# A change to a kernel

A Trainium2 kernel in raw Bass. Each change is traced through the code before it is run; then its result is given, and at the end why.

## The inputs

From the reference program:

~~~python
D_MODEL = 1024
BATCH = 1
SEQ = 512
DEPTH = 1
DEC_BATCH = 8
DEC_SEQ = 16
PAST_LEN = 256
CHUNK = 64
EPS = 1e-6
ROPE_BASE = 10000.0
RET_HEADS = 8
RET_DK = 64
RET_DV = 64
MLA_HEADS = 8
MLA_NOPE = 64
MLA_ROPE = 32
MLA_V = 64
MLA_Q_RANK = 256
MLA_KV_RANK = 256
Q_BLOCK = 128
RET_QK_W = RET_HEADS * RET_DK
RET_V_W = RET_HEADS * RET_DV
MLA_OUT_W = MLA_HEADS * MLA_V
MIX_W = RET_V_W + MLA_OUT_W
IN_COLS = 2 * RET_QK_W + 2 * RET_V_W + MLA_Q_RANK + MLA_KV_RANK + MLA_ROPE
PEER_HEADS = 8
PEER_N_KEYS = 128
PEER_N_EXPERTS = PEER_N_KEYS * PEER_N_KEYS
PEER_DK = 256
PEER_TOPK = 16
PEER_BLOCK = 256
kernel_name = 'hybrid_retention_mla_peer_stream'
_drawn_inputs = setup_inputs
def setup_inputs(seed: int = 0) -> dict:
    key = jax.random.key(seed)
    ks = jax.random.split(key, 20)
    f32 = jnp.float32
    def nrm(k, shape, scale):
        return jax.random.normal(k, shape, f32) * scale
    def gain(k, shape):
        return 1.0 + 0.02 * jax.random.normal(k, shape, f32)
    return {
        'x_prompt': nrm(ks[0], (BATCH, SEQ, D_MODEL), 1.0),
        'x_sample': nrm(ks[1], (DEC_BATCH, DEC_SEQ, D_MODEL), 1.0),
        'cache_mla_ckv': nrm(ks[2], (DEPTH, DEC_BATCH, PAST_LEN, MLA_KV_RANK), 1.0),
        'cache_mla_krope': nrm(ks[3], (DEPTH, DEC_BATCH, PAST_LEN, MLA_ROPE), 1.0),
        'state_retention': nrm(ks[4], (DEPTH, DEC_BATCH, RET_HEADS, RET_DK, RET_DV), 0.5),
        'ln1_w': gain(ks[5], (DEPTH, D_MODEL)),
        'w_in': nrm(ks[6], (DEPTH, D_MODEL, IN_COLS), D_MODEL ** -0.5),
        'ret_gn_w': gain(ks[7], (DEPTH, RET_V_W)),
        'mla_q_norm_w': gain(ks[8], (DEPTH, MLA_Q_RANK)),
        'mla_w_uq': nrm(ks[9], (DEPTH, MLA_Q_RANK, MLA_HEADS, MLA_NOPE + MLA_ROPE), MLA_Q_RANK ** -0.5),
        'mla_kv_norm_w': gain(ks[10], (DEPTH, MLA_KV_RANK)),
        'mla_w_uk': nrm(ks[11], (DEPTH, MLA_KV_RANK, MLA_HEADS, MLA_NOPE), MLA_KV_RANK ** -0.5),
        'mla_w_uv': nrm(ks[12], (DEPTH, MLA_KV_RANK, MLA_HEADS, MLA_V), MLA_KV_RANK ** -0.5),
        'w_o': nrm(ks[13], (DEPTH, MIX_W, D_MODEL), MIX_W ** -0.5),
        'ln2_w': gain(ks[14], (DEPTH, D_MODEL)),
        'peer_w_q': nrm(ks[15], (DEPTH, D_MODEL, PEER_HEADS * PEER_DK), D_MODEL ** -0.5),
        'peer_sub_keys': nrm(ks[16], (DEPTH, PEER_HEADS, 2, PEER_N_KEYS, PEER_DK // 2), (PEER_DK // 2) ** -0.5),
        'peer_u': nrm(ks[17], (DEPTH, PEER_N_EXPERTS, D_MODEL), D_MODEL ** -0.5),
        'peer_v': nrm(ks[18], (DEPTH, PEER_N_EXPERTS, D_MODEL), PEER_HEADS ** -0.5),
        'lnf_w': gain(ks[19], (D_MODEL,)),
    }
def setup_inputs(seed=0):
    import zlib
    import numpy as np
    out = dict(_drawn_inputs(seed))
    spreads = {}
    factors = {'ret_gn_w': 13.089,
     'mla_q_norm_w': 7.588,
     'mla_kv_norm_w': 2.736,
     'lnf_w': 22.76,
     'ln2_w': 13.378}
    for name, (base, spread) in spreads.items():
        noise = np.random.default_rng([zlib.crc32(name.encode()), seed]).standard_normal(out[name].shape)
        drawn = base * np.exp(spread * noise) if base else spread * noise
        out[name] = jnp.asarray(drawn.astype(out[name].dtype))
    for name, factor in factors.items():
        out[name] = (out[name] * factor).astype(out[name].dtype)
    return out
~~~

## The kernel

This version passes the check below. Parts that the changes do not touch are left out, as marked.

~~~python
from contextlib import ExitStack
import numpy as np
import concourse.bass as bass
from concourse import mybir
F32 = mybir.dt.float32
U32 = mybir.dt.uint32
ALU = mybir.AluOpType
ACT = mybir.ActivationFunctionType
AX_X = mybir.AxisListType.X
P = 128
D_MODEL = 1024
SEQ = 512
# ... lines 13 to 17 left out
HEADS = 8
HD = 64
ROPE = 32
RANK = 256
QD = HD + ROPE
IN_COLS = 4 * HEADS * HD + 2 * RANK + ROPE
PROMPT_TILES = SEQ // P
TILES = PROMPT_TILES + 1
SAMPLE = PROMPT_TILES
KD = D_MODEL // P
# ... lines 28 to 30 left out
HP = 2 * HEADS
PICKS = HEADS * TOPK
PARTS = 2
# ... lines 34 to 39 stand in the diff
SCALE = float(QD) ** -0.5
OFF_Q, OFF_K, OFF_V, OFF_G = 0, 512, 1024, 1536
# ... lines 42 to 47 stand in the diff
    second_part = [("weigh", PARTS * (t - 2) + 1, 0.3)] if t >= 2 else []
    first_part = [("weigh", PARTS * (t - 1), 0.3)] if t >= 1 else []
    return ([("rotate", 0, 2.2), ("turn_qk", 0, 1.8), ("ret_scores", 0, 1.1), ("ret_sums", 0, 1.4)] + states
            + [("ret_norm", 0, 1.4), ("silu", 0, 1.2), ("stats", 0, 0.5), ("latents", 0, 0.6)] + second_part
            + [("turn_c", 0, 0.6), ("q_rope", 0, 0.5), ("q_nope", 0, 1.5), ("q_lat", 0, 1.5), ("q_lat", 1, 0.8)]
            + [("attend", i, attend) for i in range(HEADS + 3)]
# ... lines 54 to 69 stand in the diff
    shares = [share for _, _, share in steps_of(t)]
    total = UNITS - RESERVE - len(EARLY) if t == 1 else UNITS
    upto = [round(total * sum(shares[:i]) / sum(shares)) for i in range(len(shares) + 1)]
    return [after - before for before, after in zip(upto, upto[1:])]
def unit_span(t, step):
    before = (0, len(EARLY))[t] if t < 2 else UNITS * (t - 1) - RESERVE
    before += sum(slot_units(t)[:step])
    return range(before, before + slot_units(t)[step])
def units_left():
    return range(UNITS * SAMPLE - RESERVE, ALL_UNITS)
def weigh_at(number):
    g, at = divmod(number - 1, PART_UNITS)
    return g - 1 if at == 0 and PARTS * SAMPLE <= g <= NGROUPS else None
def weigh_bank(g):
    return 0 if g % 2 == 0 and g < PARTS * SAMPLE else 1
def fill_at(number):
    g, at = divmod(number - LAG // DOTS, PART_UNITS)
    return g - 1 if at == 0 and 1 <= g <= NGROUPS else None
def finish_at(number):
    t, at = divmod(number - V_AFTER + 1, UNITS)
# ... lines 90 to 123 left out
def build(nc, a, out):
    g_sample = [float(np.exp(v * DEC_SEQ)) for v in log_decay()]
    ctx = ExitStack()
    with ctx:
        def sb(name, shape, dt=F32):
# ... lines 129 to 135 stand in the diff
        wblk = sb("wblk", [P, WB, D_MODEL])
        PJ, MIX, R = 0, 3072, 4096
        work = sb("work", [P, R + 8896])
# ... lines 139 to 155 left out
        ln1 = sb("ln1", [P, KD])
# ... lines 157 to 169 left out
        hbuf = sb("hbuf", [P, 2, D_MODEL])
        xn2 = sb("xn2", [P, D_MODEL])
        ybuf = sb("ybuf", [P, D_MODEL])
# ... lines 173 to 178 left out
        rstd1 = sb("rstd1", [P, TILES])
        stat = sb("stat", [P, 64])
        def wv(lo, n, parts=P, dt=None):
            return work[0:parts, lo:lo + n]
# ... lines 183 to 194 stand in the diff
        mix = wv(MIX, D_MODEL)
        qk = wv(R, 1024)
        rtmp = wv(R + 1024, 1024)
        q_t = three(wv(R + 2048, 1024, HD), HEADS)
# ... lines 199 to 242 left out
        F = [ctx.enter_context(nc.psum_tensor(f"F{i}", [P, 512], F32)) for i in range(4)]
        acc = ctx.enter_context(nc.psum_tensor("acc", [P, D_MODEL], F32))
        xps = ctx.enter_context(nc.psum_tensor("xps", [P, D_MODEL], F32))
        def f4(i, parts=P):
# ... lines 247 to 255 stand in the diff
        st_stored = [sem(f"st_stored{i}") for i in range(2)]
        keys_in = [sem(f"keys_in{i}") for i in range(2)]
        values_in = [sem(f"values_in{i}") for i in range(2)]
        outs_done = sem("outs_done")
        new_ckv_out = sem("new_ckv_out")
# ... lines 261 to 266 stand in the diff
        mm_ss, ev_ss, mm_su, ev_su, vm_ok = sem("mm_ss"), sem("ev_ss"), sem("mm_su"), sem("ev_su"), sem("vm_ok")
# ... lines 268 to 278 left out
        wblk_used, sum_ok = sem("wblk_used"), sem("sum_ok")
        ms_2, root_2, x2_ok, tr_x2, ev_x2 = sem("ms_2"), sem("root_2"), sem("x2_ok"), sem("tr_x2"), sem("ev_x2")
        ev_pq, mm_ps, ev_ps = sem("ev_pq"), sem("mm_ps"), sem("ev_ps")
        bd_ok, be_ok, picks_ok = sem("bd_ok"), sem("be_ok"), sem("picks_ok")
# ... lines 283 to 285 left out
        xps_ok, dot_ok, rows_done = sem("xps_ok"), sem("dot_ok"), sem("rows_done")
# ... lines 287 to 304 stand in the diff
            return [(P * j, min(P, nkeys(t) - P * j)) for j in range((nkeys(t) + P - 1) // P)]
# ... lines 306 to 324 stand in the diff
            for dst, name in ((cos32, "cos32"), (sin32, "sin32"), (q_sample, "q_sample")):
                sp.dma_start(dst[:, :, :], a[name]).then_inc(consts_in[1], 16)
            sp.dma_start(w_uq[:, :, :], a["w_uq"].rearrange("(k p) n -> p k n", p=P)).then_inc(small_in, 16)
            sp.dma_start(w_ukt[:, :, :], a["w_ukt"]).then_inc(small_in, 16)
            sp.dma_start(w_uv[:, :, :], a["w_uv"].rearrange("(k p) n -> p k n", p=P)).then_inc(small_in, 16)
            for dst, name in ((ln2, "ln2"), (lnf, "lnf")):
                sp.dma_start(dst[:, :], a[name]).then_inc(gains_in, 16)
            sp.dma_start(subk[:, :, :], a["subk"]).then_inc(gains_in, 16)
            def store_y(t):
                sp.wait_ge(y_done, t + 1)
                dst = out["y_prompt"][P * t:P * t + P, :] if t < SAMPLE else out["y_sample"]
                sp.dma_start(dst, ybuf[:, :]).then_inc(y_out, 16)
            for t in range(TILES):
                if t == SAMPLE:
                    sp.wait_ge(state_ok, SAMPLE)
                    sp.dma_start(out["state_p"], state[:, :, :]).then_inc(outs_done, 16)
                    sp.wait_ge(ev_pv, SAMPLE * HEADS)
# ... lines 342 to 354 left out
                if t < SAMPLE:
                    sp.dma_start(out["ckv_p"][P * t:P * t + P, :], ckv[:, t, :]).then_inc(outs_done, 16)
# ... lines 357 to 359 left out
                dst = out["kr_p"][P * t:P * t + P, :] if t < SAMPLE else out["kr_s"]
# ... lines 361 to 371 stand in the diff
                if t == SAMPLE:
                    sp.wait_ge(new_ckv_out, 16)
                    for b in range(DEC_BATCH + 2):
                        if b < DEC_BATCH:
                            if b >= 2:
                                sp.wait_ge(mm_sc, SAMPLE * HEADS + b - 1)
# ... lines 378 to 380 left out
                        if b >= 2:
                            c = b - 2
                            if c >= 2:
                                sp.wait_ge(mm_pv, SAMPLE * HEADS + c - 1)
                            s = values_in[c % 2]
                            sp.dma_start(ca[c % 2], a["cache"][c].rearrange("(k p) c -> p k c", p=P)
                                         ).then_inc(s, 16)
# ... lines 388 to 402 stand in the diff
            store_y(SAMPLE)
            sp.wait_ge(y_out, 16 * TILES)
            sp.wait_ge(outs_done, 16 * (1 + SAMPLE + TILES))
            for i in range(2):
# ... lines 407 to 423 stand in the diff
                    pool.wait_ge(picks_ok, n // PART_PICKS + 1)
# ... lines 425 to 438 left out
            for n in range(TILES * PICKS + PART_PICKS + LAG):
                if n < TILES * PICKS:
                    gather_u(n)
                if n >= PART_PICKS + LAG:
                    gather_v(n - PART_PICKS - LAG)
# ... lines 444 to 472 stand in the diff
                        last = tr(dst[:, i, :], qk[:, HD * (4 * g + i):HD * (4 * g + i + 1)], ident[:, :])
# ... lines 474 to 554 left out
            def scores(t, u):
# ... lines 556 to 561 left out
                dst = F[u % 2]
# ... lines 563 to 616 left out
            def w_o(t, i):
# ... lines 618 to 624 stand in the diff
                                  start=(k == 0), stop=(k == KD - 1), skip_group_check=True)
                    last.then_inc(wblk_used, 1)
# ... lines 627 to 633 left out
            def query(t, i):
# ... lines 635 to 638 left out
                if t >= 1 and i == 2:
                    pe.wait_ge(ev_w, PARTS * (t - 1) + 1)
# ... lines 641 to 647 stand in the diff
                                  start=(k == 0), stop=(k == KD - 1))
                    last.then_inc(wblk_used, 1)
            def key_scores(t, g):
# ... lines 651 to 653 left out
                if g >= 2:
                    pe.wait_ge(ev_ps, 4 * t + g - 1)
                for i in range(4):
                    hp = 4 * g + i
                    last = mm(f4(1 + g % 2)[:, i, :], pq_t[:, hp, :], subk[:, hp, :], start=True, stop=True)
# ... lines 659 to 664 stand in the diff
            def weigh(g):
                pe.wait_ge(wgt_ok, g + 1)
                if g >= PARTS * SAMPLE - 1:
                    pe.wait_ge(idx_ok, 2 * TILES)
# ... lines 669 to 673 left out
                tr(F[weigh_bank(g)][:, 0:P], wgt2, ident[:, :]).then_inc(tr_w, 1)
            def first_sum(t):
                if t >= 1:
                    pe.wait_ge(y_done, t)
                else:
                    pe.wait_ge(ev_in, NIN)
# ... lines 680 to 683 left out
            def add_row(q):
# ... lines 685 to 690 left out
                at = 512 * (i % 4) + ROPE * (i // 4)
                for c in range(2):
                    last = mm(acc[ROPE * (i % 4):ROPE * (i % 4) + ROPE, 512 * c:512 * c + 512],
                              spread_w[:, at:at + ROPE], vrow[q % V_SLOTS][:, 512 * c:512 * c + 512],
                              start=False, stop=False, skip_group_check=True)
                last.then_inc(rows_done, 1)
            def unit(number):
# ... lines 698 to 706 stand in the diff
                for number, (step, i, _) in enumerate(steps_of(t)):
# ... lines 708 to 738 left out
                    elif step == "query":
                        if i < HEADS:
# ... lines 741 to 746 stand in the diff
                        turn_idx(t)
# ... lines 748 to 753 left out
        def _(act):
            copy = nc.scalar.copy
            def token_roots(first, last):
                act.wait_ge(xs_in[first], 16 * (last - first))
                for t in range(first, last):
                    if t >= 1:
                        act.wait_ge(sq_done, t)
                    nc.scalar.activation(sq_junk, xs[t], ACT.Square, accum_out=ssq1[:, t:t + 1]
                                         ).then_inc(sq_done, 1)
                act.wait_ge(ms1, 1 + (first > 0))
# ... lines 764 to 785 stand in the diff
                    copy(dst, f4(g, HD)).then_inc(ev_qk, 1)
                nc.scalar.activation(sgm, pj[:, OFF_G:OFF_G + 512], ACT.Exp, scale=-1.0).then_inc(eg_ok, 1)
            def spread_copy(t, dst, g, src):
# ... lines 789 to 792 left out
            def turn_c(t):
# ... lines 794 to 797 left out
                copy(rt, F[3][0:ROPE, 0:P]).then_inc(ev_c, 1)
# ... lines 799 to 802 left out
            def q_lat(t, k):
                if k == 0:
                    for g, bank in ((0, 3), (1, 0)):
                        act.wait_ge(tr_pe, 2 * t + g + 1)
                        spread_copy(t, qpe_t, g, f4(bank, ROPE)).then_inc(ev_pe, 1)
# ... lines 808 to 830 left out
            def copy_values(t, u):
                act.wait_ge(mm_pv, t * HEADS + u + 1)
                src = F[3][:, 0:256].rearrange("p (k n) -> p k n", k=2)
                if t < SAMPLE:
                    copy(olat[:, :, u, :], src).then_inc(ev_pv, 1)
# ... lines 836 to 840 left out
            def values_up(t):
                act.wait_ge(mm_mo, t + 1)
                copy(mix[:, 512:1024], F[0][:, :]).then_inc(ev_mo, 1)
# ... lines 844 to 847 left out
            def turn_x2(t):
                for g in range(2):
# ... lines 850 to 856 stand in the diff
                copy(sc[:, 4 * g:4 * g + 4, :], f4(1 + g % 2)).then_inc(ev_ps, 1)
            def exp_gates(t, part):
                act.wait_ge(bd_ok, PARTS * t + part + 1)
# ... lines 860 to 868 left out
            def fill(g):
                act.wait_ge(ev_w, g + 1)
                if g == 0:
                    act.wait_ge(spread_zero, 1)
                else:
                    act.wait_ge(rows_done, PAIRS * g)
                for half in range(2):
                    part = slice(HD * half, HD * half + HD)
                    dst = spread_w[part, :].rearrange("p (j x) -> p j x", j=4)[:, :, half:512:34]
                    last = copy(dst, pair_w[part, :].rearrange("p (j m) -> p j m", j=4))
                last.then_inc(spread_ok, 1)
            def finish(t):
# ... lines 881 to 883 left out
                nc.scalar.activation(ybuf[:, :], acc[:, :], ACT.Square, accum_out=stat[:, 36:37]).then_inc(sq_f, 1)
                act.wait_ge(ms_f, t + 1)
                nc.scalar.activation(stat[:, 38:39], stat[:, 37:38], ACT.Sqrt).then_inc(root_f, 1)
            def unit(number):
                if fill_at(number) is not None:
                    fill(fill_at(number))
# ... lines 890 to 899 stand in the diff
                for number, (step, i, _) in enumerate(steps_of(t)):
# ... lines 901 to 927 left out
                        nc.scalar.activation(stat[:, 31:32], stat[:, 30:31], ACT.Sqrt).then_inc(root_2, 1)
# ... lines 929 to 940 stand in the diff
                        weigh(i)
# ... lines 942 to 947 left out
        def _(dve):
# ... lines 949 to 958 left out
            def rotate(dst, src, tmp, cos, sin, heads, half):
# ... lines 960 to 963 left out
                v.tensor_tensor(d[:, :, 0, :], s[:, :, 0, :], c, ALU.mult)
                v.tensor_tensor(m[:, :, 0, :], s[:, :, 1, :], sn, ALU.mult)
                v.tensor_tensor(d[:, :, 1, :], s[:, :, 1, :], c, ALU.mult)
# ... lines 967 to 994 stand in the diff
                kd = k_sample if t == SAMPLE else k_prompt
                v.tensor_tensor(three(kdec, HEADS), three(qk[:, 512:1024], HEADS), row(kd[:, :], HD), ALU.mult
                                ).then_inc(kd_ok, 1)
            def ret_scores(t):
                if t == SAMPLE:
                    dve.wait_ge(dmask_in, 16)
                for g in range(2):
                    dve.wait_ge(mm_s, 2 * t + g + 1)
                    v.tensor_tensor(s_td[g], f4(g), dmask[:, 4 * g:4 * g + 4, :], ALU.mult).then_inc(ev_s, 1)
            def sample_state(h):
# ... lines 1005 to 1010 left out
                v.tensor_tensor(ost[0], f8(h % 2), row(q_sample[:, h, :], HD), ALU.mult).then_inc(ev_ss, 1)
# ... lines 1012 to 1016 left out
                v.scalar_tensor_tensor(st_out[h % 2].rearrange("p b e -> p (b e)"),
                                       st_in[h % 2].rearrange("p b e -> p (b e)"), g_sample[h],
                                       F[3][0:HD, :], ALU.mult, ALU.add).then_inc(ev_su, 1)
# ... lines 1020 to 1043 left out
            def silu(t):
# ... lines 1045 to 1054 left out
                v.tensor_tensor(mix[:, 0:512], ret_o, sgm, ALU.mult).then_inc(y_ok, 1)
# ... lines 1056 to 1064 left out
            def latents(t):
# ... lines 1066 to 1070 left out
                v.scalar_tensor_tensor(kv, pj[:, OFF_CKV:OFF_CKV + RANK], stat[:, 19:20], kvw[:, :],
                                       ALU.mult, ALU.mult).then_inc(c_ok, 1)
                rotate(kpe, pj[:, OFF_KPE:OFF_KPE + ROPE], ktmp, cos32[:, t, :], sin32[:, t, :], 1, ROPE // 2
                       ).then_inc(kpe_ok, 1)
            def maxima(t, u):
# ... lines 1076 to 1083 left out
                v.tensor_scalar(stat[:, 24 + u % 2:25 + u % 2], stat[:, 20 + u % 2:21 + u % 2], -SCALE, None,
                                ALU.mult).then_inc(nm_ok, 1)
            def normalise(t, u):
# ... lines 1087 to 1089 left out
                link(v.reciprocal(stat[:, 28 + u % 2:29 + u % 2], stat[:, 26 + u % 2:27 + u % 2]))
                v.tensor_scalar(prob[u % 2][:, 0:nk], prob[u % 2][:, 0:nk], stat[:, 28 + u % 2:29 + u % 2], None,
# ... lines 1092 to 1098 stand in the diff
                link(v.tensor_tensor_reduce(xn2[:, :], h, h, 1.0, 0.0, ALU.mult, ALU.add, stat[:, 30:31]))
                v.tensor_scalar(stat[:, 30:31], stat[:, 30:31], 1.0 / D_MODEL, EPS, ALU.mult, ALU.add
                                ).then_inc(ms_2, 1)
            def norm2(t):
# ... lines 1103 to 1106 left out
                v.scalar_tensor_tensor(xn2[:, :], hbuf[:, t % 2, :], stat[:, 31:32], ln2[:, :],
                                       ALU.mult, ALU.mult).then_inc(x2_ok, 1)
# ... lines 1109 to 1128 left out
            def pairs(part):
# ... lines 1130 to 1133 left out
            def places(t, part):
# ... lines 1135 to 1147 left out
            def gates(t, part):
# ... lines 1149 to 1159 left out
            def best(i):
                top16(range(2 * i, 2 * i + 2), lambda i: candf[:, i % PART, :], bv, bj)
            def turn_idx(t):
                dve.wait_ge(tr_idx, t + 1)
                for half in range(2):
                    part = slice(HD * half, HD * half + HD)
                    src = F[1][part, 0:2 * P].rearrange("p (h j x) -> p h j x", h=PARTS, j=4)[:, :, :, half:ROPE:2]
                    dst = pair_idx[part, t % 2, :].rearrange("p (h m j) -> p h j m", h=PARTS, j=4)
                    v.tensor_copy(dst, src).then_inc(idx_ok, 1)
# ... lines 1169 to 1176 left out
            def first_dot(t):
                if t >= 1:
                    dve.wait_ge(dot_ok, PICKS * t)
                else:
                    dve.wait_ge(ev_in, NIN)
                v.tensor_copy(xps[:, :], xn2[:, :]).then_inc(xps_ok, 1)
# ... lines 1183 to 1188 left out
            def finish(t):
# ... lines 1190 to 1194 left out
                v.scalar_tensor_tensor(ybuf[:, :], acc[:, :], stat[:, 39:40], lnf[:, :],
                                       ALU.mult, ALU.mult).then_inc(y_done, 1)
# ... lines 1197 to 1207 left out
            for t in range(TILES):
# ... lines 1209 to 1216 stand in the diff
                        sample_state(i)
                    elif step == "ret_norm":
# ... lines 1219 to 1234 left out
                    elif step == "residual":
                        residual(t)
# ... lines 1237 to 1242 stand in the diff
                            pairs(0)
                            best(0)
# ... lines 1245 to 1273 left out
def kernel(**inputs):
# ... lines 1275 to 1277 left out
    con = np.ascontiguousarray
# ... lines 1279 to 1281 left out
    x_all = np.concatenate([x["x_prompt"][0], x["x_sample"].reshape(P, D_MODEL)], axis=0)
    cache = x["cache_mla_ckv"][0]
    arrays.update(
# ... lines 1285 to 1291 stand in the diff
        w_ukt=con(x["mla_w_uk"][0].transpose(2, 1, 0)),
        w_uv=con(x["mla_w_uv"][0].reshape(RANK, HEADS * HD)),
        w_o=con(x["w_o"][0]),
# ... lines 1295 to 1320 left out
~~~

## The check

Each version is built for the chip and then run in the instruction-level simulator with its race detector on. The run must end, and the outputs must be finite and agree with the reference within bounds. A version can fail by a data race, a semaphore race, a deadlock, NaN or inf, wrong values, a read of memory that it has not written, or a refusal by the build. The simulator fills memory that was never written with NaN and refuses most reads of bytes that still belong to an earlier tile. The race detector takes semaphore waits and drains, with what follows from them, as order. Queue order serves between TensorE's matmuls and transposes, except in the row-tile case below; on another engine it does not order a compute instruction's write after an earlier compute instruction's read, whatever the distance. It also counts as data races, when nothing orders them, two engines on one PSUM bank and 32-partition quadrant, reads included; two matmuls from different row tiles of one tiling mode into one bank and quadrant; and two Pool instructions in which different Q7 cores both read or both write the same 16 partitions, the cores being counted from each operand's start partition. A wait on an engine's compute instruction covers its earlier compute instructions. Most reads of SBUF or PSUM bytes last written under another tensor's name are refused, padding included.

## Change 1, to the kernel above

~~~diff
--- before.py
+++ after.py
@@ -34,6 +34,8 @@
 PART_PICKS = PICKS // PARTS
 PAIRS = P // 2
 NGROUPS = TILES * PARTS
+PAIRED = (0, 2)
+IN_BLOCKS = 21
 U_SLOTS = 7
 V_SLOTS = 8
 LAG = 16
@@ -42,6 +44,19 @@
 OFF_CQ, OFF_CKV, OFF_KPE = 2048, 2304, 2560
 MASKED = -1e30
 LOWEST = -3.0e38
+def boundary(t):
+    checks = [("keys", 2, 1.7), ("keys", 3, 1.7), ("pairs", 1, 0.5), ("best", 2, 1.4), ("best", 3, 1.4),
+              ("places", 1, 0.4), ("picks", 1, 2.6), ("gates", 1, 0.8)]
+    if t not in PAIRED:
+        return checks
+    cuts = (0, 0, 1, 2, 3, 4, 6, 8, IN_BLOCKS)
+    out = []
+    for i, check in enumerate(checks):
+        out.append(check)
+        out += [("project", b, 0.5) for b in range(cuts[i], cuts[i + 1])]
+    return out
+def block_base(t):
+    return t * (KD + HP) + IN_BLOCKS * sum(s < t for s in PAIRED)
 def steps_of(t):
     attend = (1.2, 1.7, 2.1, 2.5, 2.0)[t]
     states = [("state", i, 0.8) for i in range(HEADS)] if t == SAMPLE else []
@@ -54,16 +69,15 @@
             + [("values_up", 0, 0.9), ("turn_mix", 0, 0.9)]
             + [("w_o", i, 1.5) for i in range(4)]
             + [("residual", 0, 1.5), ("norm2", 0, 1.0)] + first_part + [("turn_x2", 0, 0.9)]
-            + [("query", i, 1.5) for i in range(HEADS + 1)]
-            + [("keys", 2, 1.7), ("keys", 3, 1.7), ("pairs", 1, 0.5), ("best", 2, 1.4), ("best", 3, 1.4), ("places", 1, 0.4),
-               ("picks", 1, 2.6), ("gates", 1, 0.8), ("turn_idx", 0, 0.3)])
+            + [("query", i, 1.5) for i in range(HEADS + 1)] + boundary(t) + [("turn_idx", 0, 0.3)])
 DOTS = 2
 UNITS = PICKS // DOTS
 PART_UNITS = PART_PICKS // DOTS
 V_AFTER = PART_UNITS + LAG // DOTS
 ALL_UNITS = UNITS * TILES + V_AFTER
 RESERVE = 7
-EARLY = (("pairs", 1), ("best", 3), ("places", 1), ("gates", 1))
+EARLY = ((("pairs", 1), ("best", 3), ("places", 1), ("gates", 1))
+         + tuple(("project", b) for b in range(IN_BLOCKS - 9, IN_BLOCKS)))
 def slot_units(t):
     if t == 0:
         return [int((step, i) in EARLY) for step, i, _ in steps_of(t)]
@@ -129,7 +143,7 @@
             return ctx.enter_context(nc.sbuf_tensor(name, shape, dt))
         def sem(name):
             return ctx.enter_context(nc.semaphore(name))
-        proj_d = nc.dram_tensor("proj_d", (TILES, P, IN_COLS), F32, kind="Internal").ap()
+        proj_d = nc.dram_tensor("proj_d", (len(PAIRED), P, IN_COLS), F32, kind="Internal").ap()
         rows = sb("rows", [P, U_SLOTS + V_SLOTS, D_MODEL])
         spread_w = sb("spread_w", [P, PAIRS * ROPE])
         WB = 3
@@ -183,12 +197,13 @@
         def three(ap, k):
             return ap.rearrange("p (k n) -> p k n", k=k)
         flat_rows = rows[:, :, :].rearrange("p s n -> p (s n)")
-        xt = three(flat_rows[:, 0:TILES * D_MODEL], KD)
-        win = [three(flat_rows[:, 5120 + 4096 * i:9216 + 4096 * i], KD) for i in range(2)]
-        win.append(three(spread_w[:, 0:KD * ROPE], KD))
-        stage = three(flat_rows[:, 13312:13312 + 4 * 512], 4)
-        xs = [wv(R, D_MODEL), hbuf[:, 0, :], hbuf[:, 1, :], xn2[:, :], ybuf[:, :]]
-        sq_junk = spread_w[:, D_MODEL:2 * D_MODEL]
+        win = [three(flat_rows[:, 4096 * i:4096 * i + 4096], KD) for i in range(3)]
+        xt = three(flat_rows[:, 12288:13312], KD)
+        win.append(three(flat_rows[:, 13312:13312 + KD * ROPE], KD))
+        sq_junk = flat_rows[:, 13568:13568 + D_MODEL]
+        xs = [wv(R, D_MODEL)] + [flat_rows[:, D_MODEL * i:D_MODEL * i + D_MODEL] for i in range(SAMPLE)]
+        xt_pair = three(wv(R, 2 * D_MODEL), KD)
+        stage = three(wv(R + 2 * D_MODEL, 2 * 512), 2)
         urow = [rows[:, i, :] for i in range(U_SLOTS)]
         vrow = [rows[:, U_SLOTS + i, :] for i in range(V_SLOTS)]
         pj = wv(PJ, IN_COLS)
@@ -247,9 +262,9 @@
             return F[i][0:parts, :].rearrange("p (k n) -> p k n", k=4)
         def f8(i, parts=P):
             return F[i][0:parts, :].rearrange("p (k n) -> p k n", k=8)
-        xt_in, xs_in, consts_in, small_in = (sem("xt0_in"), sem("xt_in")), (sem("xs0_in"), sem("xs_in")), (sem("consts0_in"), sem("consts_in")), sem("small_in")
-        win_in = [sem(f"win_in{i}") for i in range(3)]
-        stored = [sem(f"stored{i}") for i in range(4)]
+        xt_in, xs_in, consts_in, small_in = (sem("xt0_in"), sem("xt_pair_in")), (sem("xs0_in"), sem("xs_in")), (sem("consts0_in"), sem("consts_in")), sem("small_in")
+        win_in = [sem(f"win_in{i}") for i in range(4)]
+        stored = [sem(f"stored{i}") for i in range(2)]
         pj_in, xres_in, wblk_in = sem("pj_in"), sem("xres_in"), [sem(f"wblk_in{i}") for i in range(WB)]
         dmask_in, gains_in = sem("dmask_in"), sem("gains_in")
         st_landed = [sem(f"st_landed{i}") for i in range(2)]
@@ -261,6 +276,7 @@
         y_out = sem("y_out")
         sq_done, ms1, root1, rstd1_ok = sem("sq_done"), sem("ms1"), sem("root1"), sem("rstd1_ok")
         xt_ok, mm_in, ev_in = sem("xt_ok"), sem("mm_in"), sem("ev_in")
+        xt_pair_ok, ev_pj = sem("xt_pair_ok"), sem("ev_pj")
         dve_step, act_step = sem("dve_step"), sem("act_step")
         qk_ok, tr_qk, ev_qk = sem("qk_ok"), sem("tr_qk"), sem("ev_qk")
         mm_s, ev_s, mm_oi, mm_os, mm_up = sem("mm_s"), sem("ev_s"), sem("mm_oi"), sem("mm_os"), sem("mm_up")
@@ -287,18 +303,10 @@
         gel_ok, wgt_ok, tr_w, ev_w, spread_zero, spread_ok = (sem("gel_ok"), sem("wgt_ok"), sem("tr_w"), sem("ev_w"),
                                                               sem("spread_zero"), sem("spread_ok"))
         sq_f, ms_f, root_f, y_done = sem("sq_f"), sem("ms_f"), sem("root_f"), sem("y_done")
-        second = [3, 4, 0, 1, 2, 5]
-        items = [(cb, 0) for cb in range(6)] + [(cb, t) for cb in second for t in range(1, TILES)]
-        loads = [(0, 0), (1, 1), (2, 0), (3, 1), (4, 0), (5, 2), (0, 1), (1, 0), (2, 1)]
-        NIN = len(items)
-        last_beside = [name for name, i, _ in steps_of(0)].index("query") + HEADS - 1
-        halves = 2 * (NIN - 6)
-        def beside_first(step):
-            at = [halves * min(k, last_beside + 1) // (last_beside + 1) for k in (step, step + 1)]
-            return [(6 + m // 2, m % 2) for m in range(at[0], at[1])]
+        loads = [(0, 0), (1, 1), (2, 2), (3, 0), (4, 1), (5, 3)]
+        NIN = len(loads)
         banks = [acc[:, 0:512], acc[:, 512:1024], xps[:, 0:512], xps[:, 512:1024]]
         width = [512] * 5 + [ROPE]
-        stores = [16 * len(range(6 + (i - 6) % 4, NIN, 4)) for i in range(4)]
         def nkeys(t):
             return P * (t + 1) if t < SAMPLE else PAST + DEC_SEQ
         def pieces(t):
@@ -306,19 +314,18 @@
         block = ctx.enter_context(nc.Block())
         @block.sync
         def _(sp):
-            sp.dma_start(xt[:, :, 0:P], a["x_t"][:, :, 0:P]).then_inc(xt_in[0], 16)
+            sp.dma_start(xt, a["x_t"][:, :, 0:P]).then_inc(xt_in[0], 16)
             sp.dma_start(ln1[:, :], a["ln1"]).then_inc(xt_in[0], 16)
             sp.dma_start(xs[0], a["x_all"][0:P, :]).then_inc(xs_in[0], 16)
-            sp.wait_ge(win_in[0], 16 * 2)
+            sp.wait_ge(win_in[1], 16)
             for dst, name in ((cos64, "cos64"), (sin64, "sin64"), (dmask, "d_prompt")):
                 sp.dma_start(dst[:, :, :], a[name]).then_inc(consts_in[0], 16)
             for dst, name in ((k_prompt, "k_prompt"), (ident, "ident")):
                 sp.dma_start(dst[:, :], a[name]).then_inc(consts_in[0], 16)
-            sp.wait_ge(win_in[0], 16 * 3)
-            sp.dma_start(xt[:, :, P:], a["x_t"][:, :, P:]).then_inc(xt_in[1], 16)
+            sp.wait_ge(mm_in, 4)
             for t in range(1, TILES):
                 sp.dma_start(xs[t], a["x_all"][P * t:P * t + P, :]).then_inc(xs_in[1], 16)
-            sp.wait_ge(mm_in, 6)
+            sp.wait_ge(mm_in, NIN)
             for dst, name in ((gnw, "gn"), (q_prompt, "q_prompt"), (qnw, "qn"), (kvw, "kvn"), (s_decay, "s_decay"),
                               (k_sample, "k_sample"), (own, "own"), (count16, "count16")):
                 sp.dma_start(dst[:, :], a[name]).then_inc(consts_in[1], 16)
@@ -361,11 +368,11 @@
                 sp.dma_start(dst, kpe).then_inc(outs_done, 16)
                 if t >= 2:
                     sp.wait_ge(sum_ok, t - 1)
-                else:
-                    sp.wait_ge(sq_done, TILES)
                 sp.dma_start(hbuf[:, t % 2, :], a["x_all"][P * t:P * t + P, :]).then_inc(xres_in, 16)
-                if 1 <= t < SAMPLE:
-                    sp.dma_start(pj, proj_d[t + 1]).then_inc(pj_in, 16)
+                if t - 1 in PAIRED:
+                    for i in range(2):
+                        sp.wait_ge(stored[i], 48 * (t // 2 + 1))
+                    sp.dma_start(pj, proj_d[t // 2]).then_inc(pj_in, 16)
                 if t == SAMPLE - 1:
                     sp.wait_ge(ev_s, 2 * SAMPLE)
                     sp.dma_start(dmask[:, :, :], a["d_sample"]).then_inc(dmask_in, 16)
@@ -388,15 +395,23 @@
                             sp.dma_start(ca_n[c % 2], out["ckv_s"][DEC_SEQ * c:DEC_SEQ * c + DEC_SEQ, :]
                                          ).then_inc(s, 16)
                 for i in range(KD + HP):
-                    n = t * (KD + HP) + i
+                    n = block_base(t) + i
                     if n >= WB:
                         sp.wait_ge(wblk_used, n - WB + 1)
                     src = a["w_o"][P * i:P * i + P, :] if i < KD else a["w_q"][i - KD]
                     sp.dma_start(wblk[:, n % WB, :], src).then_inc(wblk_in[n % WB], 16)
-                if t == 0:
-                    for i in range(4):
-                        sp.wait_ge(stored[i], stores[i])
-                    sp.dma_start(pj, proj_d[1]).then_inc(pj_in, 16)
+                if t in PAIRED:
+                    for b in range(IN_BLOCKS):
+                        n = block_base(t) + KD + HP + b
+                        sp.wait_ge(wblk_used, n - WB + 1)
+                        if b < IN_BLOCKS - 1:
+                            dst, src = wblk[:, n % WB, :], a["w_in"][b // 4, :, D_MODEL * (b % 4):D_MODEL * (b % 4 + 1)]
+                        else:
+                            dst, src = wblk[:, n % WB, 0:KD * ROPE], a["w_in_pe"]
+                        sp.dma_start(dst, src).then_inc(wblk_in[n % WB], 16)
+                        if b == 1:
+                            sp.wait_ge(mm_ps, 4 * (t + 1))
+                            sp.dma_start(xt_pair, a["x_t"][:, :, P * (t + 1):P * (t + 3)]).then_inc(xt_in[1], 16)
                 if t >= 2:
                     store_y(t - 2)
             store_y(SAMPLE - 1)
@@ -407,17 +422,14 @@
                 sp.wait_ge(st_stored[i], 16 * HEADS // 2)
         @block.gpsimd
         def _(pool):
-            for n, (cb, buf) in enumerate(loads):
-                if n >= 2 and buf < 2:
-                    pool.wait_ge(mm_in, n - 1 if n < 6 else 6 + SAMPLE * (n - 5))
-                pool.dma_start(win[buf][:, :, 0:width[cb]],
-                               a["w_in"][:, 512 * cb:512 * cb + width[cb]].rearrange("(k p) n -> p k n", p=P)
-                               ).then_inc(win_in[buf], 16)
+            for cb, buf in loads:
+                if cb in (3, 4):
+                    pool.wait_ge(mm_in, cb - 2)
+                src = a["w_in"][cb] if cb < 5 else a["w_in_pe"]
+                pool.dma_start(win[buf].rearrange("p k n -> p (k n)"), src).then_inc(win_in[buf], 16)
+            nc.gpsimd.memset(spread_w[:, :], 0.0).then_inc(spread_zero, 1)
             pool.wait_ge(mm_in, NIN)
             pool.wait_ge(sq_done, TILES)
-            nc.gpsimd.memset(spread_w[:, :], 0.0).then_inc(spread_zero, 1)
-            for i in range(4):
-                pool.wait_ge(stored[i], stores[i])
             def gather_u(n):
                 t, pick = divmod(n, PICKS)
                 if n % PART_PICKS == 0:
@@ -444,29 +456,42 @@
         @block.tensor
         def _(pe):
             mm, tr = nc.tensor.matmul, nc.tensor.transpose
-            def project_in(n, half):
-                cb, t = items[n]
-                load = cb if n < 6 or cb >= 3 else 6 + cb
-                buf = loads[load][1]
-                if t <= 1 and half == 0:
-                    pe.wait_ge(win_in[buf], 16 * sum(b == buf for _, b in loads[:load + 1]))
-                if half == 0:
-                    pe.wait_ge(xt_ok, KD if t == 0 else 2 * KD)
-                if n >= 4 and half == 0:
-                    pe.wait_ge(ev_in, n - 3)
-                for k in range(KD // 2 * half, KD // 2 * half + KD // 2):
-                    last = mm(banks[n % 4][:, 0:width[cb]], xt[:, k, P * t:P * t + P],
-                              win[buf][:, k, 0:width[cb]], start=(k == 0), stop=(k == KD - 1))
-                if half == 1:
-                    last.then_inc(mm_in, 1)
-            for n in range(6):
-                for half in range(2):
-                    project_in(n, half)
+            def project_first(cb, buf):
+                pe.wait_ge(win_in[buf], 16 * (1 + (cb in (3, 4))))
+                pe.wait_ge(xt_ok, KD)
+                if cb >= 4:
+                    pe.wait_ge(ev_in, cb - 3)
+                for k in range(KD):
+                    last = mm(banks[cb % 4][:, 0:width[cb]], xt[:, k, :], win[buf][:, k, :],
+                              start=(k == 0), stop=(k == KD - 1))
+                last.then_inc(mm_in, 1)
+            for cb, buf in loads:
+                project_first(cb, buf)
             pe.wait_ge(consts_in[0], 16 * 5)
+            def project(t, b):
+                p, cb = t // 2, b // 4
+                n = block_base(t) + KD + HP + b
+                if b == 0:
+                    pe.wait_ge(xt_pair_ok, KD * (p + 1))
+                if b % 4 == 0:
+                    if cb < 2:
+                        pe.wait_ge(ev_ps, 4 * t + 3 + cb)
+                    else:
+                        pe.wait_ge(ev_pj, 12 * p + 2 * (cb - 1))
+                pe.wait_ge(wblk_in[n % WB], 16 * (n // WB + 1))
+                ks = range(2 * (b % 4), 2 * (b % 4) + 2) if cb < 5 else range(KD)
+                for i, k in enumerate(ks):
+                    for tile in range(2):
+                        last = mm(F[2 * (cb % 2) + tile][:, 0:width[cb]], xt_pair[:, k, P * tile:P * tile + P],
+                                  wblk[:, n % WB, width[cb] * i:width[cb] * i + width[cb]],
+                                  start=(k == 0), stop=(k == KD - 1), skip_group_check=True)
+                last.then_inc(wblk_used, 1)
             def turn_qk(t):
                 pe.wait_ge(qk_ok, t + 1)
                 if t >= 1:
                     pe.wait_ge(idx_ok, 2 * t)
+                if t - 1 in PAIRED:
+                    pe.wait_ge(ev_pj, 12 * (t // 2 + 1))
                 for g in range(4):
                     dst = f4(g, HD)
                     for i in range(4):
@@ -618,7 +643,7 @@
                 if i == 0:
                     pe.wait_ge(ev_mix, 2 * (t + 1))
                 for k in (2 * i, 2 * i + 1):
-                    n = t * (KD + HP) + k
+                    n = block_base(t) + k
                     pe.wait_ge(wblk_in[n % WB], 16 * (n // WB + 1))
                     for half, bank in ((0, 3), (1, 0)):
                         last = mm(F[bank][:, :], mix_t[:, k, :], wblk[:, n % WB, 512 * half:512 * half + 512],
@@ -641,7 +666,7 @@
                 if g >= 2 and i % 2 == 0:
                     pe.wait_ge(ev_pq, 4 * t + g - 1)
                 for hp in (2 * i, 2 * i + 1):
-                    n = t * (KD + HP) + KD + hp
+                    n = block_base(t) + KD + hp
                     pe.wait_ge(wblk_in[n % WB], 16 * (n // WB + 1))
                     for k in range(KD):
                         last = mm(f4(bank)[:, hp % 4, :], wblk[:, n % WB, P * k:P * k + P], x2_t[:, k, :],
@@ -659,6 +684,8 @@
                 last.then_inc(mm_ps, 1)
             def turn_idx(t):
                 pe.wait_ge(eidx_f_ok, PARTS * (t + 1))
+                if t in PAIRED:
+                    pe.wait_ge(ev_pj, 12 * (t // 2) + 10)
                 for part in range(PARTS):
                     last = tr(F[1][:, P * part:P * part + P], eidx_f[:, P * part:P * part + P], ident[:, :])
                 last.then_inc(tr_idx, 1)
@@ -698,9 +725,6 @@
                 for n in rows_at(number):
                     add_row(n)
             def run_units(t, step):
-                if t == 0:
-                    for n, half in beside_first(step):
-                        project_in(n, half)
                 for number in unit_span(t, step):
                     unit(number)
             for t in range(TILES):
@@ -741,6 +765,8 @@
                             query(t, i)
                         if i >= 2 and i % 2 == 0:
                             key_scores(t, i // 2 - 1)
+                    elif step == "project":
+                        project(t, i)
                     elif step == "weigh":
                         weigh(i)
                     elif step == "turn_idx":
@@ -764,22 +790,33 @@
                 nc.scalar.activation(rstd1[:, first:last], ssq1[:, first:last], ACT.Sqrt).then_inc(root1, 1)
             token_roots(0, 1)
             act.wait_ge(rstd1_ok, 1)
-            def project_in(n):
-                cb, t = items[n]
-                act.wait_ge(mm_in, n + 1)
-                if n >= 10:
-                    act.wait_ge(stored[n % 4], 16 * ((n - 6) // 4))
-                dst = pj[:, 512 * cb:512 * cb + width[cb]] if t == 0 else stage[:, n % 4, 0:width[cb]]
-                nc.scalar.activation(dst, banks[n % 4][:, 0:width[cb]], ACT.Copy, scale=rstd1[:, t:t + 1]
-                                     ).then_inc(ev_in, 1)
-                if t >= 1:
-                    act.wait_ge(ev_in, n + 1)
-                    act.dma_start(proj_d[t, :, 512 * cb:512 * cb + width[cb]], dst).then_inc(stored[n % 4], 16)
-            for n in range(6):
-                project_in(n)
-            token_roots(1, TILES)
-            act.wait_ge(rstd1_ok, 2)
+            for cb in range(NIN):
+                act.wait_ge(mm_in, cb + 1)
+                nc.scalar.activation(pj[:, 512 * cb:512 * cb + width[cb]], banks[cb % 4][:, 0:width[cb]], ACT.Copy,
+                                     scale=rstd1[:, 0:1]).then_inc(ev_in, 1)
+            def scale_pair(t):
+                act.wait_ge(xt_in[1], 16 * (t // 2 + 1))
+                for k in range(KD):
+                    nc.scalar.activation(xt_pair[:, k, :], xt_pair[:, k, :], ACT.Copy, scale=ln1[:, k:k + 1]
+                                         ).then_inc(xt_pair_ok, 1)
+            def project(t, cb):
+                p, w = t // 2, width[cb]
+                act.wait_ge(wblk_used, block_base(t) + KD + HP + min(4 * cb + 4, IN_BLOCKS))
+                if t == 0 and cb == 0:
+                    act.wait_ge(rstd1_ok, 2)
+                nc.scalar.activation(pj[:, 512 * cb:512 * cb + w], F[2 * (cb % 2)][:, 0:w], ACT.Copy,
+                                     scale=rstd1[:, t + 1:t + 2]).then_inc(ev_pj, 1)
+                if 3 * p + cb // 2 > 0:
+                    act.wait_ge(stored[cb % 2], 16 * (3 * p + cb // 2))
+                nc.scalar.activation(stage[:, cb % 2, 0:w], F[2 * (cb % 2) + 1][:, 0:w], ACT.Copy,
+                                     scale=rstd1[:, t + 2:t + 3]).then_inc(ev_pj, 1)
+                act.wait_ge(ev_pj, 12 * p + 2 * cb + 2)
+                act.dma_start(proj_d[p, :, 512 * cb:512 * cb + w], stage[:, cb % 2, 0:w]
+                              ).then_inc(stored[cb % 2], 16)
             def turn_qk(t):
+                if t - 1 in PAIRED:
+                    for i in range(2):
+                        act.wait_ge(stored[i], 48 * (t // 2 + 1))
                 for g in range(4):
                     act.wait_ge(tr_qk, 4 * t + g + 1)
                     dst = (q_t, q_t, k_t, k_t)[g][:, 4 * (g % 2):4 * (g % 2) + 4, :]
@@ -850,7 +887,9 @@
                     act.wait_ge(tr_x2, 2 * t + g + 1)
                     copy(x2_t[:, 4 * g:4 * g + 4, :], f4(1 + g)).then_inc(ev_x2, 1)
             def copy_queries(t, g):
-                act.wait_ge(wblk_used, t * (KD + HP) + KD + 4 * g + 4)
+                if g == 0:
+                    act.wait_ge(outs_done, 32 * (t + 1))
+                act.wait_ge(wblk_used, block_base(t) + KD + 4 * g + 4)
                 copy(pq_t[:, 4 * g:4 * g + 4, :], f4(3 if g % 2 == 0 else 0)).then_inc(ev_pq, 1)
             def copy_key_scores(t, g):
                 act.wait_ge(mm_ps, 4 * t + g + 1)
@@ -890,10 +929,6 @@
                 if finish_at(number) is not None:
                     finish(finish_at(number))
             def run_units(t, step):
-                if t == 0:
-                    for n, half in beside_first(step):
-                        if half == 1:
-                            project_in(n)
                 for number in unit_span(t, step):
                     unit(number)
             for t in range(TILES):
@@ -929,12 +964,19 @@
                     elif step == "turn_x2":
                         turn_x2(t)
                     elif step == "query":
+                        if t == 0 and i == 0:
+                            token_roots(1, TILES)
                         if i % 2 == 1 and i < HEADS:
                             copy_queries(t, i // 2)
                         if i >= 2 and i % 2 == 0:
                             copy_key_scores(t, i // 2 - 1)
                         if i == 8:
+                            if t in PAIRED:
+                                scale_pair(t)
                             exp_gates(t, 0)
+                    elif step == "project":
+                        if i % 4 == 3 or i == IN_BLOCKS - 1:
+                            project(t, i // 4)
                     elif step == "picks":
                         exp_gates(t, i)
                     elif step == "weigh":
@@ -967,28 +1009,27 @@
                 link(v.tensor_tensor(m[:, :, 1, :], s[:, :, 0, :], sn, ALU.mult))
                 v.tensor_tensor(d[:, :, 0, :], d[:, :, 0, :], m[:, :, 0, :], ALU.subtract)
                 return v.tensor_tensor(d[:, :, 1, :], d[:, :, 1, :], m[:, :, 1, :], ALU.add)
-            def scale_xt(first, last):
-                dve.wait_ge(xt_in[first], 16 if first else 32)
-                for k in range(KD):
-                    v.tensor_scalar(xt[:, k, P * first:P * last], xt[:, k, P * first:P * last], ln1[:, k:k + 1], None,
-                                    ALU.mult).then_inc(xt_ok, 1)
+            dve.wait_ge(xt_in[0], 32)
+            for k in range(KD):
+                v.tensor_scalar(xt[:, k, :], xt[:, k, :], ln1[:, k:k + 1], None, ALU.mult).then_inc(xt_ok, 1)
             def token_roots(first, last):
                 dve.wait_ge(sq_done, last)
                 v.tensor_scalar(ssq1[:, first:last], ssq1[:, first:last], 1.0 / D_MODEL, EPS, ALU.mult, ALU.add
                                 ).then_inc(ms1, 1)
-                dve.wait_ge(root1, 1 + first)
+                dve.wait_ge(root1, 1 + (first > 0))
                 v.reciprocal(rstd1[:, first:last], rstd1[:, first:last]).then_inc(rstd1_ok, 1)
-            scale_xt(0, 1)
             token_roots(0, 1)
-            scale_xt(1, TILES)
             dve.wait_ge(consts_in[0], 16 * 5)
             o3 = three(ret_o, HEADS)
             def rotate_qk(t):
                 if t == 0:
-                    dve.wait_ge(ev_in, 6)
+                    dve.wait_ge(ev_in, NIN)
+                elif t - 1 in PAIRED:
+                    dve.wait_ge(picks_ok, PARTS * t)
+                    dve.wait_ge(ev_pj, 12 * (t // 2 + 1))
                 else:
                     dve.wait_ge(picks_ok, PARTS * t)
-                    dve.wait_ge(pj_in, 16 * t)
+                    dve.wait_ge(pj_in, 16 * (t // 2))
                 rotate(qk, pj[:, 0:1024], rtmp, cos64[:, t, :], sin64[:, t, :], 2 * HEADS, HD // 2
                        ).then_inc(qk_ok, 1)
                 dve.wait_ge(qk_ok, t + 1)
@@ -1092,7 +1133,7 @@
                                 ALU.mult).then_inc(p_ok, 1)
             def residual(t):
                 h = hbuf[:, t % 2, :]
-                dve.wait_ge(wblk_used, t * (KD + HP) + KD)
+                dve.wait_ge(wblk_used, block_base(t) + KD)
                 dve.wait_ge(xres_in, 16 * (t + 1))
                 v.tensor_tensor(h[:, 0:512], h[:, 0:512], F[3][:, :], ALU.add)
                 link(v.tensor_tensor(h[:, 512:1024], h[:, 512:1024], F[0][:, :], ALU.add))
@@ -1209,8 +1250,6 @@
                 for number, (step, i, _) in enumerate(steps_of(t)):
                     if step == "rotate":
                         rotate_qk(t)
-                        if t == 0:
-                            token_roots(1, TILES)
                     elif step == "ret_scores":
                         ret_scores(t)
                     elif step == "state":
@@ -1237,6 +1276,8 @@
                     elif step == "norm2":
                         norm2(t)
                     elif step == "query":
+                        if t == 0 and i == 0:
+                            token_roots(1, TILES)
                         if i == 3 or i == 5:
                             key_top16(t, (i - 3) // 2)
                         elif i == 6:
@@ -1285,7 +1326,8 @@
         x_all=x_all,
         x_t=con(x_all.T.reshape(KD, P, TILES * P).transpose(1, 0, 2)),
         ln1=con(x["ln1_w"][0].reshape(KD, P).T),
-        w_in=con(x["w_in"][0]),
+        w_in=con(x["w_in"][0][:, 0:2560].reshape(KD, P, 5, 512).transpose(2, 1, 0, 3).reshape(5, P, KD * 512)),
+        w_in_pe=con(x["w_in"][0][:, 2560:].reshape(KD, P, ROPE).transpose(1, 0, 2).reshape(P, KD * ROPE)),
         gn=spread(x["ret_gn_w"][0]), qn=spread(x["mla_q_norm_w"][0]), kvn=spread(x["mla_kv_norm_w"][0]),
         ln2=spread(x["ln2_w"][0]), lnf=spread(x["lnf_w"]),
         w_uq=con(x["mla_w_uq"][0].reshape(RANK, HEADS * QD)),
~~~

### Trace

1. The hunks, in order.
 - Constants, `boundary`, `block_base`, `EARLY`: 21 `project` steps after t=0 and t=2; schedule only.
 - `proj_d`: two tiles instead of five.
 - Views: `win`, `xt`, `sq_junk`, `xs[1..4]` in `rows`; `xt_pair`, `stage` in `work` from R.
 - Semaphores: `win_in` 4, `stored` 2, new `xt_pair_ok`, `ev_pj`; `NIN`=6.
 - Sync: start-up loads, `pj` reload, 21 more `wblk` loads, `xt_pair` load.
 - Pool: six weight loads, earlier memset.
 - Tensor: `project_first`, `project` into F0..F3, waits in `turn_qk` and `turn_idx`.
 - Scalar: `scale_pair`, `project`, `token_roots(1, TILES)` at query 0, an `outs_done` wait.
 - Vector: `xt` scaling, `rotate_qk` waits, `block_base`.
 - Host: `w_in` as (5,P,4096), `w_in_pe` as (P,256).

2. Start-up views, in columns of `rows` (15360). win0 is 0..4096, win1 to 8192, win2 to 12288, xt to 13312, win3 to 13568, `sq_junk` to 14592. They are disjoint. cb3 reloads win0 after `mm_in` 1 and cb4 reloads win1 after `mm_in` 2. PE waits `win_in` 32 for both and 16 for the others. Sync's `wait_ge(win_in[1], 16)` is met only by cb1, since cb4 is issued after PE has consumed cb1. Do `xs[1..4]` at 0..4096 hit win0 in use? Sync waits `mm_in` 4, so cb0 and cb3 are finished. Closed.

3. Start-up banks. cb4 and cb5 reuse banks 0 and 1 under `ev_in` 1 and 2, after Scalar's copies of cb0 and cb1. `first_sum` and `first_dot` wait `ev_in` 6. Pool's gathers wait `mm_in` 6 and `sq_done` 5, which covers the weights, `xt`, `xs[1..4]` and the junk. The memset of `spread_w` needs no earlier wait, because no start-up view lives there now.

4. Does dropping the `sq_done` wait before the `hbuf` load race? `xs` no longer uses `hbuf`, `xn2` or `ybuf`. `xs[0]` at R is read by Square, and Vector's `token_roots(0,1)` waits `sq_done` 1 before `rotate_qk` writes `qk`. Closed.

5. The second token roots. Four loads give `xs_in[1]`=64, matching 16*(5-1). Scalar and Vector meet at query 0 through `sq_done` 5, `ms1` 2, `root1` 2 and `rstd1_ok` 2. Scalar waits the last before its first `project`. No cycle appears: Sync issued the loads long before.

6. Block numbering. `block_base` gives 0, 45, 69, 114, 138. At t=0 the projection blocks are n=24..44, and at t=2 n=93..113. Sync waits `wblk_used` n-2 for slot n%3, i.e. block n-3 used; PE waits 16*(n//3+1). Each block gives one `wblk_used`. Scalar waits base+24+min(4cb+4,21): 28 for cb0 and 45 for cb5 at t=0. `residual` and `copy_queries` use the same base. Consistent.

7. Weight layout. Host transpose (2,1,0,3) gives [cb][p][k][n]. Block b takes 1024 columns from 1024*(b%4), that is k=2(b%4) and the next; PE reads `512*i`. For b=20, 256 columns are loaded and PE reads `32*i` over eight k. `start` is true only at k=0 and the two tiles use different banks, so one group's clear does not touch the other, as the Trainium skill's PSUM page requires.

8. PSUM order. cb0 writes F0 and F1. Query groups used F3 and F0, key scores F1 and F2. PE waits `ev_ps` 4t+3, so Scalar has read g0, g1, g2. F0's last query copy precedes g3's key scores, whose input is `pq_t`; that wait is among lines left out, but Scalar's in-order copy of g3 queries at query 7 feeds it. cb1 waits 4t+4, covering F2. cb2 waits `ev_pj` 12p+2, both cb0 copies; cb5 waits 12p+8, cb3 read. `turn_idx` writes F1 after 12p+10, cb4 read. `turn_qk` waits 12(p+1). At t=1 that is 12, at t=3 it is 24. No printed `weigh` step falls inside the boundary, and `weigh_at` is active only from group 8. Closed.

9. `xt_pair` and `pj`. The DMA lands tiles t+1 and t+2: 1,2 then 3,4. `xt_in[1]` is 16 then 32; eight scalings give `xt_pair_ok` 8 then 16. Scalar reads `ln1` after `mm_in`, which follows Vector's wait on `xt_in[0]`. A [P,1] scale is a legal ACTIVATE operand. Scalar writes `pj` for tile t+1; `rotate_qk(1)` and `(3)` wait `ev_pj` 12 and 24.

10. `stage` and `proj_d`. The first cb0 and cb1 need no store wait; cb2 waits 16, cb4 32, and p=1 starts at 48. The store follows `ev_pj` 12p+2cb+2, so the copy has completed. Each `stored` gets 48 per pair. Sync waits 48 at t=1 and 96 at t=3, then loads `proj_d[0]` and `[1]`; `pj_in` is 16 and 32, as `rotate_qk(2)` and `(4)` want. `turn_qk` on Scalar waits the same stores before `q_t` overwrites `stage`. Closed.

11. Does another tensor live in R..R+3072 while `xt_pair` and `stage` do? `qk` and `rtmp` are idle after the head of the tile. Sync waits `mm_ps` 4(t+1), so PE has finished `x2_t` and `pq_t`. The key scratch of Vector is defined in lines 199-242, left out. `rotate_qk` waits `picks_ok` before writing `qk`, which could hint at scratch there, but no printed line places one.

12. `outs_done` 32(t+1). Two stores per tile for t=0..3 give 32..128; at t=4 `state_p` and `kr_s` bring 160. Could `state_p` meet the 128 of t=3? Sync's last t=3 block, n=137, waits `wblk_used` 135, which is hp 12. That is in group 3, and group 3 waits `ev_pq` of g0 and g1, after Scalar passed its wait. Ordered.

13. Units and deadlock. `EARLY` has 4+9=13. t=1 runs 64-7-13=44 from 13 to 57, and t=2 starts at 64-7=57. Early units 0..12 are dots 0..25, inside part 0; `fill_at` starts at number 40. Sync at b=1 has issued blocks 24 and 25, then waits `mm_ps`, which needs neither `xt_pair` nor later blocks. `store_y(0)` now comes after the t=2 projection blocks; the finish for tile 0 is unit 103 and for tile 1 unit 167, the latter in t=3. No cycle.

14. Weighing. Every printed count and bank hand-over closes. The riskiest access is the `xt_pair` DMA into `work`, ordered by `sp.wait_ge(mm_ps, 4 * (t + 1))` and the `outs_done` wait; hidden Vector scratch there would make a data race. The forecast is a pass.

Verdict before the run: it passes the check (chance of passing: 77 in 100).

### Result

The version deadlocked.

~~~text
DeadlockException: Deadlock detected!
simulate(): machine quiescent with 17 timeline(s) still parked — deadlock:
  core 0 I-10656: parked on SemWait { wait: SyncWait { sync_type: semaphore, id: 226, ant_name: Some("ev_w"), wait_mode: sem_ge_imm, wait_value: Some(1), wait_reg: None }, receive_overhead_ns: 4 }
  core 0 I-11988: parked on SemWait { wait: SyncWait { sync_type: semaphore, id: 223, ant_name: Some("gel_ok"), wait_mode: sem_ge_imm, wait_value: Some(1), wait_reg: None }, receive_overhead_ns: 7 }
  core 0 I-209: parked on SemWait { wait: SyncWait { sync_type: semaphore, id: 189, ant_name: Some("wblk_used"), wait_mode: sem_ge_imm, wait_value: Some(54), wait_reg: None }, receive_overhead_ns: 0 }
[cut]
~~~

## Trying a fix

`ev_w` 1 fits Scalar's `fill(0)` and `gel_ok` 1 likely Vector's hidden `weigh(0)`; Sync's `wblk_used` 54 is n=56, with 53 blocks used, so PE is before query 0. The message is cut. At t=1 the shares before `weigh(0)` are 44.1 of 69.6. Thirteen early units plus round(44*44.1/69.6)=28 put units 0..40 first. Unit 40 is `fill(0)`, which needs that same weigh. Before the change the count was 38. The nine added `EARLY` entries set this off. A repair must leave 32 to 40 units before the step. The same slip at t=2: the projection share 0.5 makes the total 84.8, so `weigh(2)` follows 57+37=94 units, short of the 96 that complete its dots. Both schedule lines need mending; moving the waits would not supply missing dots.

~~~diff
--- before.py
+++ after.py
@@ -54,5 +54,5 @@
     for i, check in enumerate(checks):
         out.append(check)
-        out += [("project", b, 0.5) for b in range(cuts[i], cuts[i + 1])]
+        out += [("project", b, 0.1) for b in range(cuts[i], cuts[i + 1])]
     return out
 def block_base(t):
@@ -78,5 +78,5 @@
 RESERVE = 7
 EARLY = ((("pairs", 1), ("best", 3), ("places", 1), ("gates", 1))
-         + tuple(("project", b) for b in range(IN_BLOCKS - 9, IN_BLOCKS)))
+         + tuple(("project", b) for b in range(IN_BLOCKS - 5, IN_BLOCKS)))
 def slot_units(t):
     if t == 0:
~~~

Nine early units put 9+30=39 before `weigh(0)`, within 32 to 40. At t=2 the total is 76.4, giving 66 units before `weigh(1)` (64 to 72) and 98 before `weigh(2)` (96 to 104). Tiles 3 and 4 keep their counts, and the unit total is unchanged. The remaining risk is a race that the early deadlock hid, above all between the `xt_pair` or `stage` range in `work` and left-out scratch views. The counts favour a pass. Chance of passing: 77 in 100.

The patched version passed the check.

The pass confirms the two hunks together. The parked waits of the first cycle were observed; the t=2 shortfall rests on arithmetic, and neither hunk was run alone. The wait of Vector's left-out weigh was a guess. The body of Scalar's weigh and the line that raises `ev_w` are left out too, so the chain from that weigh to `ev_w` is inferred from the semaphore names, the parked waits and the pass. "A repair must leave 32 to 40 units before the step" holds only while `weigh(0)` needs 32 units of dots and `fill(0)` stays at unit 40. The patch, not run on a chip, cures the order without adding waits, still by rounding, and gives up units beside four early projections.

## Why change 1 failed

The deciding rule comes from the code: an engine stops at its wait, and here the signal depends on a step later in its own program. The kernel before the change was protected by its count alone: 4 early units and round(53*44.1/69.6)=34 more ran before the t=1 weigh, so unit 40 came after it.

The t=2 rule is the mirror image: a weigh needs every dot of its group, so `weigh(2)` needs units 64..95 first. Before the change the shares of t=2 totalled 74.3, and 57+42=99 units preceded it. By the printed arithmetic the projection steps brought that below 96; no run shows this shortfall by itself.

The Trainium skill's "Debugging Trainium Hangs" names an unsatisfiable set of waits as a cause of hangs, so a chip should hang on the failing version too (not run).

The trace in hindsight. Step 13 went wrong. It wrote "t=1 runs 64-7-13=44 from 13 to 57" and "`fill_at` starts at number 40", then used the 40 only to clear the early units of t=0. It took for granted that unit 40 still came after `("weigh", 0, 0.3)`, and closed with "No cycle". Summing the printed shares up to `norm2` and applying `round(total * sum(shares[:i]) / sum(shares))` would have placed it. The same sum at t=2 shows `weigh(2)` ahead of its last dots.

Step 1 dismissed `EARLY` and `boundary` as "schedule only", which is where both slips lie: `EARLY` shifts t=1, and the shares that `boundary` adds stretch t=2. Step 14's "Every printed count and bank hand-over closes" is false for the same reason, since the count of 41 units before the t=1 weigh does not close, and its forecast of a pass rests on step 13's "No cycle".

Step 8's "active only from group 8" is off by one: `weigh_at` returns `g - 1`, so group 7 is the first. That does not alter its conclusion. Step 12's counts hold on recount.

To carry over. When a change alters how many numbered units run early or how they are apportioned among steps, recompute which step each waiting unit (here `fill`) lands in, and check that it follows the step on the same engine that its signal depends on. Check also that each step that consumes units' results, here a weigh, still follows the last unit it needs.
